# A change to a kernel

A Trainium2 kernel in raw Bass. Each change is traced through the code before it is run; then its result is given, and at the end why.

## The inputs

From the reference program:

~~~python
D_MODEL = 2048
BATCH = 1
SEQ = 256
DEPTH = 1
MIX_WIDTH = D_MODEL
SSM_WIDTH = MIX_WIDTH // 2
SSM_GROUP = 16
SSM_GROUPS = SSM_WIDTH // SSM_GROUP
SSM_STATE = 64
DT_MIN = 1e-3
DT_MAX = 1e-1
QK_NOPE_DIM = 128
QK_ROPE_DIM = 64
V_HEAD_DIM = 128
MLA_WIDTH = MIX_WIDTH - SSM_WIDTH
MLA_HEADS = MLA_WIDTH // V_HEAD_DIM
Q_LORA_RANK = D_MODEL // 4
KV_LORA_RANK = D_MODEL // 8
ROPE_THETA = 10000.0
Q_BLOCK = 128
IN_WIDTH = SSM_WIDTH + Q_LORA_RANK + KV_LORA_RANK + QK_ROPE_DIM
D_FF = ((8 * D_MODEL // 3 + 255) // 256) * 256
CONV_WIDTH = 3
RMS_EPS = 1e-6
_first_inputs = first_inputs
_narrow_inputs = first_inputs
CHUNK = 64
HEAD_DIM = 64
D_SSD = D_MODEL
D_RWKV = D_MODEL
D_MIX = D_SSD + D_RWKV
SSD_HEADS = D_SSD // HEAD_DIM
SSD_GROUPS = 4
SSD_HPG = SSD_HEADS // SSD_GROUPS
SSD_STATE = 128
CONV_WIDTH_2 = 4
D_XBC = D_SSD + 2 * SSD_GROUPS * SSD_STATE
RWKV_HEADS = D_RWKV // HEAD_DIM
DECAY_LORA = 96
AAA_LORA = 96
GATE_LORA = 256
GATED_NORM_EPS = 1e-5
def setup_inputs(seed=0):
    out = dict(first_inputs(seed))
    for name, value in second_inputs(seed + 1).items():
        if name != "x":
            out[name + "_2"] = value
    return out
def setup_inputs(seed=0):
    import zlib
    import numpy as np
    out = dict(_drawn_inputs(seed))
    spreads = {}
    factors = {}
    for name, (base, spread) in spreads.items():
        noise = np.random.default_rng([zlib.crc32(name.encode()), seed]).standard_normal(out[name].shape)
        drawn = base * np.exp(spread * noise) if base else spread * noise
        out[name] = __import__('jax').numpy.asarray(drawn.astype(out[name].dtype))
    for name, factor in factors.items():
        out[name] = (out[name] * factor).astype(out[name].dtype)
    return out
~~~

## The kernel

This version passes the check below. Parts that the changes do not touch are left out, as marked.

~~~python
import math
from contextlib import ExitStack
import numpy as np
import concourse.bass as bass
from concourse import mybir
F32 = mybir.dt.float32
F32R = mybir.dt.float32r
I32 = mybir.dt.int32
ALU = mybir.AluOpType
ACT = mybir.ActivationFunctionType
X = mybir.AxisListType.X
MUL, ADD, SUB, MAX, MIN = ALU.mult, ALU.add, ALU.subtract, ALU.max, ALU.min
T = 256
TH = 128
# ... lines 15 to 20 left out
SCRATCH = 1024
BASE = SCRATCH + 128
NTOT = 57040
NARENA = NTOT - RAW * SLOT - 2 * CUT * PIECE
# ... lines 25 to 31 stand in the diff
            ("norm1_g_2", 16), ("dw0", 24), ("dw1", 24), ("dw2", 24), ("dw3", 24),
            ("ssd_conv_b_2", 24), ("ssd_norm_g_2", 16), ("mu_r", 16), ("mu_k", 16), ("mu_v", 16),
            ("mu_wd", 1), ("mu_ad", 1), ("mu_gd", 2), ("rwkv_w0_2", 16), ("rwkv_a0_2", 16),
            ("rwkv_k_k_2", 16), ("rwkv_k_a_2", 16), ("rwkv_r_k_2", 16), ("rwkv_gn_w_2", 16),
# ... lines 36 to 67 left out
    def wait_ge(self, sem, value):
        if value > self.seen.get(sem.name, 0):
            self.seen[sem.name] = value
            self.e.wait_ge(sem, value)
# ... lines 72 to 121 left out
    for _ in g:
        next(g, None)
        yield
def timed(*items):
    n = 0
    for begin, g in items:
        while n < begin:
            n += 1
            yield
        for _ in g:
            n += 1
            yield
AFTER, PAIRS, ROUNDS, STEPS = 24, 56, 20, 100
def second_mixer(main, block, tail, after, *early):
    def heads(e):
        return timed(*((PAIRS + ROUNDS * b + 5 * e, chain(block(2 * b + e, 0), block(2 * b + e, 1))) for b in range(8)))
# ... lines 138 to 144 stand in the diff
    outs = timed(*((OPEN + 6 * c + 9, output(c)) for c in range(8)))
    run(mix((main, 1), (pairs[0], 1), (pairs[1], 1), (ahead, 1), (outs, 1), (setup, 1)))
SHARED = (1, 3, 6, 9, 11, 13)
CLOSING = PAIRS + 8 * ROUNDS + 12
def last_mixer(main, quad, turn, norm, *more):
    quads = [timed(*((8 * j + 4 * p, quad(2 * j + p)) for j in range(4))) for p in range(2)]
    norms = timed(*((36 + 3 * g, norm(g)) for g in range(4)))
    run(mix(*((g, 1) for g in more), (main, 1), (quads[0], 1), (quads[1], 1), (timed((3, turn)), 1), (norms, 1)))
def run(*gens):
    for g in gens:
        for _ in g:
            pass
class Weights:
    def __init__(self, d):
        self.d, self.loads, self.pieces, self.ends, self.tiles = d, [], [], {}, 0
        self.whole, self.cutting, self.place = set(), [], {}
    def load(self, src, n, whole=False):
# ... lines 162 to 176 left out
        self.t0, self.nt, self.k0, self.step, self.wide, self.whole = t0, nt, k0, step, wide, whole
# ... lines 178 to 236 left out
def program(nc, d, out):
    with ExitStack() as ctx:
# ... lines 239 to 251 left out
        top = [0]
        def alloc(*shape, dt=F32):
            n = int(np.prod(shape))
            o = top[0]
            top[0] += (n + 7) // 8 * 8
            assert top[0] <= NARENA, top[0]
            return shaped(at(o, n, dt), shape)
        def within(o, *shape, dt=F32):
            return shaped(at(o, int(np.prod(shape)), dt), shape)
        raw = at(NARENA, RAW * SLOT)
        cut = [at(NARENA + RAW * SLOT + 2 * c * PIECE, 2 * PIECE, F32R) for c in range(CUT)]
# ... lines 263 to 277 left out
        s5_pe, s5_v, s5_a, s5_g = (signal(f"s5_{e}") for e in ("pe", "dve", "act", "pool"))
# ... lines 279 to 302 left out
        def C(name, a=0, b=None):
            o, n = CST_AT[name]
            return cst[:, o + a:o + (n if b is None else b)]
# ... lines 306 to 311 left out
        ident, ones, blk = C("ident"), C("ones"), C("blk")
# ... lines 313 to 317 left out
        base = top[0]
        hno = top[0]
# ... lines 320 to 326 left out
        s5 = {n: alloc(32) for n in ("dt", "mag", "phi", "kf", "r", "sn", "cs", "sh", "ar", "ai", "den",
                                     "zr", "zi", "t1", "t2", "are", "mag2")}
        Cz = [alloc(32, 32) for _ in range(2)]
        Bw = [alloc(8, 128) for _ in range(2)]
        xsq = within(top[0], 16, T)
        Bw1 = [alloc(8, 128) for _ in range(2)]
        Cz1 = [alloc(32, 32) for _ in range(2)]
        K0 = alloc(8, 128)
        tabs = [[alloc(NB, TH) for _ in range(2)] for _ in range(2)]
# ... lines 336 to 346 stand in the diff
        cqn = within(hno2, 4, T)
        ckn = within(hno2 + 2048, 2, T)
        kz = within(hno2 + 3072, 2, T)
        pt2 = [(within(hno2 + 512 * n, T), within(hno2 + 512 * n + T, T)) for n in range(4)]
        y = u
        wzo = top[0]
        wz = [tuple(alloc(2, 2, TH) for _ in range(3)) for _ in range(2)]
        aB = [within(wzo, 32, 32), within(wzo + 1024, 32, 32)]
        t1_, t2_ = within(wzo + 2048, 32, 16), within(wzo + 2560, 32, 16)
        qn, kn = hn[:, 0:8, :], hn[:, 8:16, :]
        qpo = top[0]
        qp = alloc(4, T)
        Bc = [within(qpo, 32, 16), within(qpo + 512, 32, 16)]
        o = h[:, 8:16, :]
        vt = h[:, 0:8, :].rearrange("p (a b) c -> p a (b c)", a=2)
        pos = within(qpo, T)
        pf_ = within(qpo + T, 2 * T)
# ... lines 364 to 371 left out
        top[0] = ffo + 2 * 22 * T
        cvs = [alloc(2, T) for _ in range(4)]
        sums = [alloc(T) for _ in range(4)]
        top[0] = ffo + 2 * 22 * T
# ... lines 376 to 379 left out
        top[0] = ffo
# ... lines 381 to 412 left out
        m3, bm, s32 = C("m3"), C("bm"), C("s32")
# ... lines 414 to 425 left out
        top[0] = mark
        z = alloc(16, T)
        assert top[0] <= bufo + 2 * 2560
        top[0] = bufo + 3 * 2560
# ... lines 430 to 509 left out
        def square_of(N, i):
            if N in N_ssd:
                return (*sqb, spare, rl)[i]
            return xsq[:, i, :] if N is N_attn else (xb3 if N is N_two else sqb)[(N.q0 + i) % 2]
        def total_of(N):
            return sqb if N is N_mla else (spare, xb3[2])
# ... lines 516 to 519 left out
        def weight_of(N, i):
            return w12[:, i:i + 1] if N is N_two else W(N.weight[0], N.weight[1] + i)
# ... lines 522 to 524 left out
            return raw[:, r * SLOT + o:r * SLOT + o + n], (ld_raw[r], 16 * (i // RAW + 1))
        def hi_of(j):
            return cut[weights.place[j] % CUT][:, 0:weights.pieces[j][2]]
        def lo_of(j):
# ... lines 529 to 535 stand in the diff
            e = math.floor(math.log2(rest))
            q_ = math.floor(rest / 2.0 ** (e - bits + 1)) * 2.0 ** (e - bits + 1)
            PC.append(q_)
            rest -= q_
        PC.append(float(np.float32(rest)))
        scale = float((128 + 64) ** -0.5)
        def tensor_program(pe):
            def linear(L, rhs, ready, *begin, free=(), done=None):
                for w in begin:
                    pe.wait_ge(*w)
                for what, t, kc, at_ in L.walk():
# ... lines 547 to 552 left out
                    elif what == "tile" and n >= len(L.banks):
# ... lines 554 to 593 left out
            def add_total(N):
                pe.wait_ge(*(mla_g if N is N_mla else glu_g)["sum", 7])
                pe.matmul(banks[N.bank][:, 0:T], ones, total_of(N)[0], start=True, stop=True).then_inc(
                    *sum_pe((N.id,)))
            def add_sums(*Ns):
                for N in Ns:
                    pe.wait_ge(*norm_g["add", N.q0 + 15])
                    pe.matmul(banks[N.bank][:, 0:T], ones, SUMMED[N.id], start=True, stop=True).then_inc(
# ... lines 602 to 645 left out
            def s5_pair(c, p):
# ... lines 647 to 800 left out
            def solve(b):
                for e in range(2):
                    pe.wait_ge(*wkv_v["prep", 2 * b + e])
                for j in range(4):
                    hf, i = j // 2, 2 * b + j % 2
                    for e in range(2):
                        R = HALVES[e]
# ... lines 808 to 941 left out
            def turn_dt():
                R = slice(96, 128)
# ... lines 944 to 1044 left out
        def vector_program(v):
# ... lines 1046 to 1091 left out
            def low(N):
# ... lines 1093 to 1106 left out
            def both_rates(*ready):
# ... lines 1108 to 1120 left out
                v.reciprocal(ms, rl).then_inc(*norm_v(("rm",)))
                yield
                v.wait_ge(*norm_v["rm"])
# ... lines 1124 to 1165 left out
            def sincos(sig, ang, kf, r, cs, sh, act, name):
                v.tensor_scalar(kf, ang, 1.0 / (2 * math.pi), MAGIC, MUL, ADD).then_inc(*sig())
                v.wait_ge(*sig.last)
                v.tensor_scalar(kf, kf, MAGIC, None, SUB).then_inc(*sig())
                v.wait_ge(*sig.last)
                v.scalar_tensor_tensor(out=r, in0=kf, scalar=-PC[0], in1=ang, op0=MUL, op1=ADD).then_inc(*sig())
                for c in PC[1:]:
                    v.wait_ge(*sig.last)
                    v.scalar_tensor_tensor(out=r, in0=kf, scalar=-c, in1=r, op0=MUL, op1=ADD).then_inc(*sig())
                v.wait_ge(*sig.last)
                v.tensor_scalar(r, r, 3.1415925, -3.1415925, MIN, MAX).then_inc(*sig((name, "angle")))
# ... lines 1177 to 1180 left out
                v.tensor_scalar(cs, sh, -2.0, 1.0, MUL, ADD).then_inc(*sig((name, "cos")))
            def s5_first():
                k = s5
                v.wait_ge(*s5_a["dt"])
                v.tensor_tensor(k["t1"], WR("lr"), k["dt"], MUL).then_inc(*s5_v(("lrdt",)))
                v.tensor_tensor(k["phi"], WR("li"), k["dt"], MUL).then_inc(*s5_v(("phi",)))
            def s5_params():
                k = s5
                v.wait_ge(*s5_v["phi"])
                yield from sincos(s5_v, k["phi"], k["kf"], k["r"], k["cs"], k["sh"], s5_a, "phi")
                v.wait_ge(*s5_v.last)
                v.wait_ge(*s5_a["mag"])
                v.tensor_tensor(k["are"], k["mag"], k["cs"], MUL).then_inc(*s5_v())
                v.tensor_tensor(k["ai"], k["mag"], k["sn"], MUL).then_inc(*s5_v())
                v.tensor_tensor(k["mag2"], k["mag"], k["mag"], MUL).then_inc(*s5_v(("a",)))
                v.wait_ge(*s5_v.last)
                v.tensor_scalar(k["ar"], k["are"], -1.0, None, ADD).then_inc(*s5_v())
                v.tensor_tensor(k["den"], WR("lr"), WR("lr"), MUL).then_inc(*s5_v())
                v.tensor_tensor(k["t1"], WR("li"), WR("li"), MUL).then_inc(*s5_v())
                v.wait_ge(*s5_v.last)
                v.tensor_tensor(k["den"], k["den"], k["t1"], ADD).then_inc(*s5_v())
# ... lines 1202 to 1205 left out
                v.tensor_tensor(k["t1"], k["ar"], WR("lr"), MUL).then_inc(*s5_v())
                v.tensor_tensor(k["t2"], k["ai"], WR("li"), MUL).then_inc(*s5_v())
                v.wait_ge(*s5_v.last)
                v.tensor_tensor(k["t1"], k["t1"], k["t2"], ADD).then_inc(*s5_v())
                v.wait_ge(*s5_v.last)
                v.tensor_tensor(k["zr"], k["t1"], k["den"], MUL).then_inc(*s5_v())
                v.wait_ge(*s5_v.last)
                v.tensor_tensor(k["t1"], k["ai"], WR("lr"), MUL).then_inc(*s5_v())
                v.tensor_tensor(k["t2"], k["ar"], WR("li"), MUL).then_inc(*s5_v())
                v.wait_ge(*s5_v.last)
                v.tensor_tensor(k["t1"], k["t1"], k["t2"], SUB).then_inc(*s5_v())
                v.wait_ge(*s5_v.last)
                v.tensor_tensor(k["zi"], k["t1"], k["den"], MUL).then_inc(*s5_v())
# ... lines 1219 to 1222 left out
            def s5_ab():
# ... lines 1224 to 1233 left out
                v.tensor_tensor(t1_, t1_, t2_, SUB).then_inc(*s5_v(("ab", 1)))
                v.tensor_tensor(t3, Bc[0], aim, MUL).then_inc(*s5_v())
# ... lines 1236 to 1241 left out
                v.tensor_tensor(t3, t3, t2_, ADD).then_inc(*s5_v(("ab",)))
                v.wait_ge(*s5_v["ab"])
                v.tensor_tensor(t2_, Cc[0], ni, MUL).then_inc(*s5_v())
                v.tensor_tensor(Ch[0], Cc[0], zr, MUL).then_inc(*s5_v())
                yield
                v.tensor_tensor(Ch[1], Cc[1], nr, MUL).then_inc(*s5_v(("c", 1)))
                v.wait_ge(*s5_v["c", 1])
                v.tensor_tensor(Ch[1], Ch[1], t2_, ADD).then_inc(*s5_v(("c", 2)))
                v.wait_ge(*s5_a["ab"])
                v.tensor_tensor(t1_, Cc[1], ni, MUL).then_inc(*s5_v(("c", 3)))
                yield
                v.wait_ge(*s5_v["c", 3])
                v.tensor_tensor(Ch[0], Ch[0], t1_, ADD).then_inc(*s5_v(("cz",)))
                v.wait_ge(*s5_v["cz"])
# ... lines 1256 to 1258 left out
                v.tensor_tensor(t3, Ch[1], are, MUL).then_inc(*s5_v())
                v.wait_ge(*s5_v["c", 4])
                v.tensor_tensor(t1_, t1_, t2_, ADD).then_inc(*s5_v(("c", 5)))
                v.wait_ge(*s5_v["c", 5])
                v.tensor_tensor(t2_, Ch[0], aim, MUL).then_inc(*s5_v(("c", 6)))
# ... lines 1264 to 1283 stand in the diff
                                banks[4][:, 0:256].rearrange("p (c o) -> p c o", c=8).unsqueeze(2).broadcast_to(
# ... lines 1285 to 1337 stand in the diff
                wa, wb, wc = wz[k % 2]
                cb, sb_ = (tabs[c % 2][n][:, 2 * p:2 * p + 2, :].unsqueeze(2).broadcast_to([128, 2, 2, TH])
# ... lines 1340 to 1347 stand in the diff
                v.tensor_tensor(wb, bk, sb_, MUL).then_inc(*s5_v(("bu", k)))
                yield
                v.wait_ge(*s5_g["c1", k])
                for r in range(2):
                    for e in range(2):
                        j = 4 * c + 2 * p + e
                        mg = s5["mag2"][:, j:j + 1].broadcast_to([128, TH])
# ... lines 1355 to 1361 left out
                v.wait_ge(*s5_g["c", k])
                v.tensor_tensor(wa[:, :, 0, :], wb[:, :, 0, :], wc[:, :, 1, :], SUB).then_inc(*s5_v(("st", k)))
                yield
            def s5_output(c):
                v.wait_ge(*s5_pe["y", 2 * c + 1])
                if c:
                    v.wait_ge(*s5_a["y", c - 1])
# ... lines 1369 to 1373 left out
            def angles():
                v.wait_ge(ld_pos, 16)
                v.tensor_copy(pos, posi[:, 0:2 * T:2]).then_inc(*mla_v())
                v.wait_ge(*mla_v.last)
                v.tensor_scalar(pos, pos, C("ifr"), None, MUL).then_inc(*mla_v())
                v.wait_ge(*mla_v.last)
                yield from sincos(mla_v, pos, ak, ar_, csn, ash, mla_a, "rope")
                yield
# ... lines 1382 to 1390 left out
            def head(i):
# ... lines 1392 to 1398 left out
                v.scalar_tensor_tensor(out=sa[:, 0:n], in0=banks[b][:, 0:n], scalar=-scale,
                                       in1=C("zc", 128 - 128 * hf, 256), op0=MUL, op1=SUB).then_inc(*mla_v())
# ... lines 1401 to 1408 left out
            def mla():
# ... lines 1410 to 1415 left out
                def turn_q(t):
                    if t == 0:
                        norm_rate(N_kv)
                    elif t == 2:
                        rope(0, kpe)
                        v.wait_ge(*mla_v.last)
                        for e in range(2):
                            v.tensor_scalar(kz[:, e, :], kpe, C("kp", e, e + 1), None, MUL).then_inc(
# ... lines 1424 to 1486 left out
            def small(t):
                raw_shift(L_sm, t, bank_of(L_sm, t))
                if t == 0:
                    R = slice(96, 128)
# ... lines 1491 to 1497 left out
            def steps_dt():
                R = slice(96, 128)
# ... lines 1500 to 1536 left out
                v.tensor_tensor_scan(cs_[R, :], C("ones", 0, 1)[R, :].broadcast_to([32, T]), p, 0.0, MUL,
                                     ADD).then_inc(*dt_v(("cs",)))
# ... lines 1539 to 1552 left out
                v.tensor_tensor_scan(s3, C("rm"), s1, 0.0, MUL, ADD).then_inc(*wkv_v(("cum", i)))
# ... lines 1554 to 1612 left out
            def block(i, hf):
# ... lines 1614 to 1642 left out
                for e in range(2):
                    R = HALVES[e]
# ... lines 1645 to 1649 left out
                for c in range(4):
                    R, sn = HALVES[0], sbd[2 * e_ + (c + 1) % 2]
# ... lines 1652 to 1737 left out
                    v.tensor_tensor(cbm[:, g, 0:256], b[:, 0:256], C("cm"), MUL).then_inc(*ssd_v())
                    v.tensor_tensor(cbm[:, g, 256:384], b[:, 256:384], C("cm", 0, 128), MUL).then_inc(
                        *ssd_v(("cb", g)))
# ... lines 1741 to 1752 left out
            def quad(q):
                yield
                for i in (2 * q, 2 * q + 1):
# ... lines 1756 to 1760 left out
                    for e in range(2):
                        hd, x = 2 * i + e, e * T
                        v.tensor_scalar(w[:, e, 0:256], b[:, x:x + T], csT[:, 0, hd:hd + 1], 0.0, SUB, MIN).then_inc(
# ... lines 1764 to 1767 left out
                for i in (2 * q, 2 * q + 1):
# ... lines 1769 to 1771 left out
                    v.tensor_tensor(w, w, cbm[:, i // 4, :].unsqueeze(1).broadcast_to([128, 2, 384]), MUL).then_inc(
# ... lines 1773 to 1785 left out
            def halves_of_y():
                for n in range(2):
                    for i in range(8 * n, 8 * n + 8, 2):
                        v.wait_ge(*ssd_a["vv", i])
                        v.tensor_tensor(vvr[:, 1, i, :], yl[:, i, :], vvr[:, 0, i, :].bitcast(F32), SUB).then_inc(
# ... lines 1791 to 1809 left out
            def setup():
                yield from s5_params()
                ab = s5_ab()
                next(ab)
                factors()
                yield
# ... lines 1816 to 1827 stand in the diff
            for i in range(16):
                v.wait_ge(ld_x[i // 4], 16)
                low(N_attn)(i)
# ... lines 1831 to 1834 left out
            first_mixer(chain(first_layer(), paired(mla()), flight(head, 16, 4), paired(mla_out())), setup(),
                        s5_pair, s5_tables, s5_output)
# ... lines 1837 to 1839 left out
            gates = Lag(L_glu, glu, low(N_ssm))
            run(linear(L_glu, gates))
            gates.tail()
            out = Lag(L_out2, rated(N_ssm, "ssm", L_out2), lambda t: None, low(N_ffn))
# ... lines 1844 to 1889 left out
        def scalar_program(a):
            cuts = [0]
            def cut_to(j):
                while cuts[0] < min(j, len(weights.pieces)):
# ... lines 1894 to 1901 left out
                    a.activation(hi_of(k), src, ACT.Copy).then_inc(*hi_a(("hi", k)))
# ... lines 1903 to 1910 left out
            def square(N, i, *ready):
# ... lines 1912 to 1924 left out
                a.activation(square_of(N, i), N.chunks[i], ACT.Square).then_inc(*norm_a(("sq", q)))
            def high(N, i):
                a.activation(N.outs[i][0], N.chunks[i], ACT.Copy, scale=weight_of(N, i)).then_inc(
# ... lines 1928 to 1938 left out
            def norm_highs(N):
                for i in range(N.nk):
                    if isinstance(N.outs[i], tuple):
                        a.wait_ge(*norm_v["x", N.x0 + i])
                        a.activation(N.outs[i][0], xb3[(N.x0 + i) % 3], ACT.Copy).then_inc(*norm_a(("hi", N.x0 + i)))
            def copy_out(dst, bank, L, t, *name):
                a.wait_ge(*lin_pe["tile", L.number(t)])
                a.activation(dst, banks[bank][:, 0:T], ACT.Copy).then_inc(*ev_a(name))
            def s5_params():
                k = s5
                a.activation(k["dt"], WR("ldt"), ACT.Exp).then_inc(*s5_a(("dt",)))
                a.wait_ge(*s5_v["lrdt"])
                a.activation(k["mag"], k["t1"], ACT.Exp).then_inc(*s5_a(("mag",)))
            def first_squares():
                k = s5
                for n in range(5):
                    if n == 1:
                        a.wait_ge(*s5_v["phi", "angle"])
                        a.activation(k["sn"], k["r"], ACT.Sin).then_inc(*s5_a())
                        a.activation(k["sh"], k["r"], ACT.Sin, scale=0.5).then_inc(*s5_a(("phi", "half")))
                    else:
                        for i in range(4 * max(n - 1, 0), 4 * max(n - 1, 0) + 4):
                            a.activation(xsq[:, i, :], h[:, i, :], ACT.Square).then_inc(
                                *norm_a(("sq", N_attn.q0 + i)))
                    yield
            def weighted_x():
                for i in range(16):
                    a.wait_ge(*norm_a["sq", N_attn.q0 + i])
                    a.wait_ge(*norm_v["lo", N_attn.x0 + i])
                    a.activation(h[:, i, :], h[:, i, :], ACT.Copy, scale=W("attn_norm_w", i)).then_inc(
                        *norm_a(("xw", i)))
                    if i % 6 == 5:
                        yield
                yield
            def blocks(pairs, name):
                for dst, src in pairs:
                    for e, R in enumerate(HALVES):
                        a.activation(dst[R, :, 16 * e:16 * e + 16], src[R, :, :], ACT.Copy).then_inc(
                            *s5_a(*([(name,)] if dst is pairs[-1][0] and e else [])))
            def s5_ab():
                a.wait_ge(*s5_g["zero", 0])
# ... lines 1980 to 1982 left out
            def s5_transposed():
                for r in range(2):
                    for n in range(2):
                        a.wait_ge(*s5_pe["abT", r, n])
                        a.activation(Bw1[r][:, 4 * n:4 * n + 4, :].rearrange("p a b -> p (a b)"),
                                     banks[4 + 2 * r + n][:, :], ACT.Copy).then_inc(*s5_a(("abT", r, n)))
                yield
            def s5_cz():
                a.wait_ge(*s5_v["cz"])
                blocks(((Cz[0], Ch[0]), (Cz[1], Ch[1])), "cz")
                yield
            def s5_ca():
                a.wait_ge(*s5_g["zero", 1])
                a.wait_ge(*s5_v["ca"])
                blocks(((Cz1[0], t1_), (Cz1[1], t3)), "ca")
                yield
            def s5_output(c):
                a.wait_ge(*s5_v["s", c])
# ... lines 2001 to 2026 stand in the diff
                yield
                yield
                yield
                a.wait_ge(*mla_v["rope", "angle"])
                a.activation(ssn, ar_, ACT.Sin).then_inc(*mla_a())
                a.activation(ash, ar_, ACT.Sin, scale=0.5).then_inc(*mla_a(("rope", "half")))
                yield
            def head(i):
# ... lines 2035 to 2039 left out
                a.activation(sa[:, 0:n], sa[:, 0:n], ACT.Exp, bias=s4[:, 0:1], scale=-1.0,
# ... lines 2041 to 2045 left out
                a.activation(dg4[i % 4], ident, ACT.Copy, scale=s4[:, 3:4]).then_inc(*mla_a(("dg", i)))
# ... lines 2047 to 2051 left out
                a.activation(sb_[:, 0:n], banks[b][:, 0:n], ACT.Copy).then_inc(*mla_a(("pT", i)))
                yield
                a.wait_ge(*mla_pe["o", i])
                a.activation(o[:, hd, hf * 128:(hf + 1) * 128], banks[b][:, 0:128], ACT.Copy).then_inc(
                    *mla_a(("o", i)))
            def mla():
# ... lines 2058 to 2071 left out
                for hf in range(2):
                    for n in range(2):
                        a.wait_ge(*lin_pe["uv", hf, n])
                        a.activation(vt[:, hf, n * 512:(n + 1) * 512], banks[n][:, :], ACT.Copy).then_inc(
                            *ev_a(("v", hf, n)))
                    yield
            def mla_out():
# ... lines 2079 to 2088 left out
                def cut_y(t):
                    if t < 14 and t % 2:
                        a.wait_ge(*s5_a["y", t // 2])
                        a.activation(hnr[:, 0, t // 2, :], y[:, t // 2, :], ACT.Copy).then_inc(*glu_a(("yhi", t // 2)))
                yield from linear(L_out, cut_y)
            def squaring(L, *key):
                Ns, key = key[0], key[1:]
                def chunk(t):
                    for N in Ns:
                        square(N, t, res_v[(*key, t)])
                    if Ns[0] is N_last and t in SHARED:
                        a.wait_ge(*norm_a.last)
                        a.activation(h[:, t, :], h[:, t, :], ACT.Copy, scale=W("norm_f_g_2", t)).then_inc(
# ... lines 2102 to 2110 left out
            def conv(t):
# ... lines 2112 to 2117 left out
                a.activation(s, sums[t % 4], ACT.Identity, bias=W("ffn_conv_b", j + 44 * val),
                             scale=W("cw2", j + 44 * val)).then_inc(*ffn_a(("id", t)))
# ... lines 2120 to 2175 left out
            def steps_dt():
                R = slice(96, 128)
# ... lines 2178 to 2191 left out
            def prep(i):
# ... lines 2193 to 2205 left out
                a.activation(pb[:, :, 1:33], s3.rearrange("p (a b) -> p a b", b=32), ACT.Exp,
                             scale=-math.exp(-0.5)).then_inc(*wkv_a())
# ... lines 2208 to 2223 left out
            def block(i, hf):
# ... lines 2225 to 2247 left out
                for c in range(4):
                    R, sn = HALVES[1], sbd[2 * e_ + (c + 1) % 2]
# ... lines 2250 to 2272 left out
            def convolved(L, dst):
                def weighted(t):
# ... lines 2275 to 2279 left out
                    a.activation(cvb[t % 2], shp[t % 2], ACT.Identity, bias=W("ssd_conv_b_2", t),
                                 scale=W("dw3", t)).then_inc(*ssd_a(("id", t)))
# ... lines 2282 to 2329 left out
            def halves_of_y():
                a.wait_ge(ld_y, 16)
                for n in range(2):
                    a.wait_ge(*lin_pe["piece", L_z.place[15, 8 * n + 7][0]])
                    for i in range(8 * n, 8 * n + 8):
                        a.activation(vvr[:, 0, i, :], yl[:, i, :], ACT.Copy).then_inc(*ssd_a(("vv", i)))
# ... lines 2336 to 2356 left out
                high(N_attn, i)
                if i == 7:
                    cut_to(1)
# ... lines 2360 to 2367 stand in the diff
            a.activation(hnr[:, 0, 7, :], y[:, 7, :], ACT.Copy).then_inc(*glu_a(("yhi", 7)))
            def glu(t):
                a.wait_ge(*lin_pe["tile", L_glu.number(t)])
                if t >= 2:
                    a.wait_ge(*glu_v["y2", t - 2])
                a.activation(sqb[t % 2], banks[t % 4][:, 0:T], ACT.Sigmoid, bias=W("ssm_b_glu", t)).then_inc(
# ... lines 2374 to 2427 left out
            a.activation(rl, banks[5][:, 0:T], ACT.Copy).then_inc(*last_a(("rate",)))
        def pool_program(g):
            def linear(L, done=None):
                for what, t, kc, at_ in L.walk():
                    if what == "done" and done:
                        done(t)
                    elif what == "step":
                        yield
            def norm(N):
                for i in range(N.nk):
                    if isinstance(N.outs[i], tuple) and N.on_pool(i):
                        x = N.x0 + i
# ... lines 2440 to 2464 stand in the diff
                sb_ = tabs[c % 2][1][:, 2 * p:2 * p + 2, :].unsqueeze(2).broadcast_to([128, 2, 2, TH])
                yield
                g.wait_ge(*s5_v["bu", k])
                g.tensor_tensor(wc[:, :, 0, :], wa[:, :, 0, :], wb[:, :, 1, :], ADD).then_inc(*s5_g())
                g.tensor_tensor(wc[:, :, 1, :], wa[:, :, 1, :], wb[:, :, 0, :], SUB).then_inc(*s5_g(("c1", k)))
# ... lines 2470 to 2476 stand in the diff
                g.wait_ge(*s5_g["c", k])
                g.tensor_tensor(wa[:, :, 1, :], wb[:, :, 1, :], wc[:, :, 0, :], ADD).then_inc(*s5_g(("st", k)))
                yield
# ... lines 2480 to 2509 left out
            def cut_y(t):
                if t < 14 and t % 2:
                    g.wait_ge(*glu_a["yhi", t // 2])
                    g.tensor_tensor(hnr[:, 1, t // 2, :], y[:, t // 2, :], hnr[:, 0, t // 2, :].bitcast(F32),
                                    SUB).then_inc(*glu_g(("ylo", t // 2)))
# ... lines 2515 to 2517 left out
            def conv(t):
                if t % 2:
# ... lines 2520 to 2526 left out
                    g.tensor_tensor(far[:, 1, j % 22, :], s[:, 1, :], far[:, 0, j % 22, :].bitcast(F32), SUB).then_inc(*ffn_g(("lo", j)))
            def gate_up(t):
                if t % 2:
                    j = t // 2
                    g.wait_ge(*ffn_a["hi2", j])
                    g.tensor_tensor(far[:, 1, j % 22, :], cvs2[j % 4], far[:, 0, j % 22, :].bitcast(F32), SUB).then_inc(*ffn_g(("lo2", j)))
            def small(t):
                if t > 1:
                    g.wait_ge(*wkv_a["gd", t - 2])
                    g.tensor_tensor(gdr[:, 1, t - 2, :], scr[5], gdr[:, 0, t - 2, :].bitcast(F32), SUB).then_inc(
                        *wkv_g(("gd", t - 2)))
            def solve(b):
# ... lines 2539 to 2545 left out
                for r in range(31):
# ... lines 2547 to 2549 left out
                    g.tensor_tensor(prod, XB[:, r + 1:32, r:r + 1].broadcast_to([128, n, r + 1]),
                                    XX[:, r:r + 1, 0:r + 1].broadcast_to([128, n, r + 1]), MUL).then_inc(*wkv_g())
# ... lines 2552 to 2556 left out
            def main():
                yield from linear(L_sm, small)
                for b in range(8):
                    if b == 0:
                        g.wait_ge(*norm_v["lo", N_two.x0 + 15])
                        for q in (XA, *gt, *bkx, *sbd):
                            g.memset(q, 0.0).then_inc(*wkv_g(*([("zero",)] if q is sbd[-1] else [])))
# ... lines 2564 to 2578 left out
            def after(b):
                yield from flight(lambda i: iter(range(7)), 2, 2)
                yield
                yield from solve(b)
            for q in (*Cz, *aB):
                g.memset(q, 0.0).then_inc(*s5_g(*([("zero", 0)] if q is aB[1] else [])))
            g.wait_ge(*norm_pe["sq", N_attn.q0 + 15])
# ... lines 2586 to 2592 stand in the diff
            def glu(t):
                g.wait_ge(*glu_v["y2", t])
                sum_squares(glu_g, N_ssm, t)
            run(linear(L_glu, glu))
# ... lines 2597 to 2602 left out
            for i in range(1, 16, 2):
                g.wait_ge(*ssd_a["vv", i])
                g.tensor_tensor(vvr[:, 1, i, :], yl[:, i, :], vvr[:, 0, i, :].bitcast(F32), SUB).then_inc(
# ... lines 2606 to 2616 left out
        def sync_program(s):
# ... lines 2618 to 2639 left out
            for r in range(2):
                s.dma_start(Cc[r], d[("cre", "cim")[r]]).then_inc(ld_c[r], 16)
# ... lines 2642 to 2677 left out
def constants():
    c = np.zeros((128, NCST), np.float32)
    def put(name, v):
        o, n = CST_AT[name]
        c[:, o:o + n] = v
# ... lines 2683 to 2692 left out
    put("perm", perm)
# ... lines 2694 to 2696 left out
    put("m3", np.concatenate([incl, strict, incl], 1))
    put("s32", (p[:, None] % 32) < np.arange(32)[None])
    put("bm", same)
    put("bm4", p[:, None] // 32 == np.arange(4)[None])
    zc = np.zeros((128, 256), np.float32)
    zc[:, 128:] = np.where(p[None] <= p[:, None], 0.0, np.finfo(np.float32).min)
    put("zc", zc)
    cm = np.ones((128, 256))
    cm[:, 0:128] = p[:, None] <= p[None]
    put("cm", cm)
    put("kp", np.stack([p < 64, p >= 64], 1))
# ... lines 2708 to 2713 stand in the diff
    return np.ascontiguousarray(w.reshape(K // 128, 128, N // M, M).transpose(2, 1, 0, 3)).reshape(
        N // M, 128, K // 128 * M)
def layout(x):
# ... lines 2717 to 2723 left out
    def put(name, v):
        o, n = VEC_AT[name]
        vec[:, o:o + n] = v
# ... lines 2727 to 2817 left out
~~~

## The check

Each version is built for the chip and then run in the instruction-level simulator with its race detector on. The run must end, and the outputs must be finite and agree with the reference within bounds. A version can fail by a data race, a semaphore race, a deadlock, NaN or inf, wrong values, a read of memory that it has not written, or a refusal by the build. The simulator fills memory that was never written with NaN and refuses most reads of bytes that still belong to an earlier tile. The race detector takes semaphore waits and drains, with what follows from them, as order. Queue order serves between TensorE's matmuls and transposes, except in the row-tile case below; on another engine it does not order a compute instruction's write after an earlier compute instruction's read, whatever the distance. It also counts as data races, when nothing orders them, two engines on one PSUM bank and 32-partition quadrant, reads included; two matmuls from different row tiles of one tiling mode into one bank and quadrant; and two Pool instructions in which different Q7 cores both read or both write the same 16 partitions, the cores being counted from each operand's start partition. A wait on an engine's compute instruction covers its earlier compute instructions. Most reads of SBUF or PSUM bytes last written under another tensor's name are refused, padding included.

## Change 1, to the kernel above

~~~diff
--- before.py
+++ after.py
@@ -25,7 +25,10 @@
 HALVES = (slice(0, 64), slice(64, 128))
 NB = 4
 CST_COLS = [("ident", 128), ("ones", 128), ("blk", 128), ("perm", 128), ("m3", 384), ("s32", 32),
-            ("bm", 128), ("bm4", 4), ("zc", 256), ("cm", 256), ("kp", 2), ("ifr", 1), ("rm", 256)]
+            ("bm", 128), ("bm4", 4), ("zc", 256), ("cm", 256), ("kp", 2), ("ifr", 1), ("rm", 256),
+            ("ramp", 128), ("magic", 1)]
+MAGIC = 12582912.0
+TURN = 6.283185
 VEC_COLS = [("attn_norm_w", 16), ("mla_q_norm_w", 4), ("mla_kv_norm_w", 2), ("ssm_out_norm_w", 8),
             ("mla_out_norm_w", 8), ("ffn_norm_w", 16), ("cw0", 88), ("cw1", 88), ("cw2", 88),
             ("ffn_conv_b", 88), ("final_norm_w", 16), ("ssm_d", 8), ("ssm_b_glu", 8),
@@ -138,7 +141,7 @@
     tails = timed(*((PAIRS + ROUNDS * (i // 2 + 1) + 5 * (i % 2), tail(i)) for i in range(16)))
     afters = timed(*((AFTER + ROUNDS * b, after(b)) for b in range(8)))
     run(mix((main, 5), (heads(0), 1), (heads(1), 1), (tails, 1), (afters, 1), *((g, 1) for g in early)))
-OPEN = 17
+OPEN = 14
 def first_mixer(main, setup, pair, tables, output):
     pairs = [timed(*((OPEN + 6 * c + 3 * p, pair(c, p)) for c in range(8))) for p in range(2)]
     ahead = timed(*((OPEN + 6 * c + 1, tables(c + 1)) for c in range(7)))
@@ -336,11 +339,8 @@
         o_ = top[0]
         bT = [cq.rearrange("p a (b c) -> p (a b) c", c=32), within(o_ - 1024, 32, 32)]
         Ch = [within(o_ - 2048, 32, 16), within(o_ - 1536, 32, 16)]
-        pwc, pws = alloc(8, 32), alloc(8, 32)
-        t3 = within(top[0], 32, 16)
-        tmpA, tmpB = alloc(NB, 64), alloc(NB, 64)
-        low_cs, low_sn = alloc(32, 16), alloc(32, 16)
-        Cc = [low_cs, low_sn]
+        t3 = alloc(32, 16)
+        Cc = [alloc(32, 16) for _ in range(2)]
         dg4 = [alloc(128) for _ in range(4)]
         hn = within(hno, 16, T)
         hno2 = hno + 4096
@@ -529,7 +529,6 @@
             return cut[weights.place[j] % CUT][:, PIECE:PIECE + weights.pieces[j][2]]
         def nrhs(kc):
             return hnr[:, :, kc, :]
-        MAGIC = 12582912.0
         PC = []
         rest = 2 * math.pi
         for bits in (8, 8, 10):
@@ -1264,20 +1263,15 @@
                 yield
                 v.wait_ge(*s5_v["c", 6])
                 v.tensor_tensor(t3, t3, t2_, SUB).then_inc(*s5_v(("ca",)))
-            def s5_powers():
+            def s5_turns():
                 k = s5
-                v.tensor_copy(pwc[:, 0, :], k["cs"]).then_inc(*s5_v())
-                v.tensor_copy(pws[:, 0, :], k["sn"]).then_inc(*s5_v())
-                for n in range(7):
-                    v.wait_ge(*s5_v.last)
-                    v.tensor_tensor(k["t1"], pwc[:, n, :], pwc[:, n, :], MUL).then_inc(*s5_v())
-                    v.tensor_tensor(k["t2"], pws[:, n, :], pws[:, n, :], MUL).then_inc(*s5_v())
-                    v.wait_ge(*s5_v.last)
-                    v.tensor_tensor(pwc[:, n + 1, :], k["t1"], k["t2"], SUB).then_inc(*s5_v())
-                    v.scalar_tensor_tensor(out=pws[:, n + 1, :], in0=pwc[:, n, :], scalar=2.0, in1=pws[:, n, :],
-                                           op0=MUL, op1=MUL).then_inc(*s5_v(("pw", n + 1)))
-                    if n in (2, 6):
-                        yield
+                v.wait_ge(*s5_v["phi", "angle"])
+                v.tensor_scalar(k["kf"], k["r"], 1.0 / math.pi, MAGIC, MUL, ADD).then_inc(*s5_v())
+                v.wait_ge(*s5_v.last)
+                v.tensor_scalar(k["kf"], k["kf"], MAGIC, None, SUB).then_inc(*s5_v())
+                v.wait_ge(*s5_v.last)
+                v.scalar_tensor_tensor(out=k["kf"], in0=k["r"], scalar=1.0 / math.pi, in1=k["kf"], op0=MUL,
+                                       op1=SUB).then_inc(*s5_v(("turns",)))
             def s5_k0():
                 v.wait_ge(*s5_pe["k0"])
                 v.tensor_tensor(K0.rearrange("p c (q o) -> p c q o", q=4),
@@ -1285,53 +1279,12 @@
                                     [128, 8, 4, 32]),
                                 C("bm4").unsqueeze(1).unsqueeze(3).broadcast_to([128, 8, 4, 32]), MUL).then_inc(
                     *s5_v(("k0",)))
-            def s5_low():
-                v.wait_ge(*s5_v["pw", 7])
-                v.wait_ge(*s5_v["c", 3])
-                v.wait_ge(*s5_a["ca"])
-                v.memset(low_cs[:, :, 0:1], 1.0).then_inc(*s5_v())
-                v.memset(low_sn[:, :, 0:1], 0.0).then_inc(*s5_v())
-                for lv in range(4):
-                    n = 1 << lv
-                    ecb = pwc[:, lv + 1, :].unsqueeze(2).broadcast_to([128, 32, n])
-                    esb = pws[:, lv + 1, :].unsqueeze(2).broadcast_to([128, 32, n])
-                    a, b = low_cs[:, :, 0:n], low_sn[:, :, 0:n]
-                    co, si = low_cs[:, :, n:2 * n], low_sn[:, :, n:2 * n]
-                    ta, tb = (q.rearrange("p a b -> p (a b)")[:, 0:32 * n].rearrange("p (g n) -> p g n", g=32)
-                              for q in (tmpA, tmpB))
-                    v.wait_ge(*s5_v.last)
-                    v.tensor_tensor(co, a, ecb, MUL).then_inc(*s5_v())
-                    v.tensor_tensor(ta, b, esb, MUL).then_inc(*s5_v())
-                    v.tensor_tensor(si, b, ecb, MUL).then_inc(*s5_v())
-                    v.tensor_tensor(tb, a, esb, MUL).then_inc(*s5_v())
-                    v.wait_ge(*s5_v.last)
-                    v.tensor_tensor(si, si, tb, ADD).then_inc(*s5_v())
-                    v.tensor_tensor(co, co, ta, SUB).then_inc(*s5_v(*([("low",)] if lv == 3 else [])))
-                    if lv:
-                        yield
             def s5_tables(c):
                 tc, tsn = tabs[c % 2]
-                G = slice(NB * c, NB * c + NB)
-                v.wait_ge(*s5_v["low"])
-                if c >= 2:
-                    v.wait_ge(*s5_g["c", 2 * c - 3])
-                for lv in range(4, 7):
-                    n = 1 << lv
-                    ecb = pwc[:, lv + 1, G].unsqueeze(2).broadcast_to([128, NB, n])
-                    esb = pws[:, lv + 1, G].unsqueeze(2).broadcast_to([128, NB, n])
-                    a, b = (low_cs[:, G, :], low_sn[:, G, :]) if lv == 4 else (tc[:, :, 0:n], None)
-                    co = tc[:, :, n:2 * n]
-                    v.wait_ge(*s5_v.last)
-                    if lv > 4:
-                        v.wait_ge(*s5_a["low", c])
-                    v.tensor_tensor(co, a, ecb, MUL).then_inc(*s5_v())
-                    if lv == 4:
-                        v.tensor_tensor(tmpA[:, :, 0:n], b, esb, MUL).then_inc(*s5_v())
-                    else:
-                        v.wait_ge(*s5_a["ta", c, lv])
-                    v.wait_ge(*s5_v.last)
-                    v.tensor_tensor(co, co, tmpA[:, :, 0:n], SUB).then_inc(*s5_v(("co", c, lv)))
-                    yield
+                v.wait_ge(*s5_a["whole", c])
+                v.scalar_tensor_tensor(out=tc, in0=tsn, scalar=MAGIC, in1=tc, op0=SUB, op1=SUB).then_inc(
+                    *s5_v(("part", c)))
+                yield
             def s5_pair(c, p):
                 k = 2 * c + p
                 bk = b45.rearrange("p (j x) -> p j x", j=2)[:, :, 0:T].rearrange("p j (r t) -> p j r t", r=2)
@@ -1340,8 +1293,7 @@
                            for n in range(2))
                 yield
                 v.wait_ge(*s5_pe["bu", k])
-                v.wait_ge(*s5_v["co", c, 6])
-                v.wait_ge(*s5_g["si", c, 6])
+                v.wait_ge(*s5_a["tab", c])
                 if k >= 2:
                     v.wait_ge(*s5_pe["y", k - 2])
                 v.tensor_tensor(wa, bk, cb, MUL).then_inc(*s5_v())
@@ -1816,12 +1768,10 @@
                 yield from rate(N_attn)
                 next(ab)
                 yield from ab
-                yield from s5_powers()
+                s5_turns()
                 s5_k0()
-                yield from s5_low()
+                yield
                 yield from s5_tables(0)
-                yield
-                yield
                 yield from angles()
             v.wait_ge(ld_vec, 16)
             s5_first()
@@ -2001,26 +1951,30 @@
                 a.activation(y[:, c, :], spare, ACT.Gelu_apprx_tanh).then_inc(*s5_a(("y", c)))
                 yield
             def s5_tables(c):
-                a.wait_ge(*s5_v["low"])
-                if c == 1:
+                tc, tsn = tabs[c % 2]
+                a.wait_ge(*s5_v["turns"])
+                if c == 0:
+                    a.wait_ge(*s5_v["ca"])
+                    a.wait_ge(*s5_a["cz"])
+                elif c == 1:
                     a.wait_ge(*s5_v["k0"])
-                if c >= 2:
+                else:
                     a.wait_ge(*s5_v["b", 2 * c - 3])
                     a.wait_ge(*s5_g["c", 2 * c - 3])
-                for q, low_ in zip(tabs[c % 2], (low_cs, low_sn)):
-                    a.activation(q[:, :, 0:16], low_[:, NB * c:NB * c + NB, :], ACT.Copy).then_inc(
-                        *s5_a(*([("low", c)] if low_ is low_sn else [])))
-                yield
-                for lv in (5, 6):
-                    n = 1 << lv
-                    a.wait_ge(*s5_v["co", c, lv - 1])
-                    a.wait_ge(*s5_g["si", c, lv - 1])
-                    a.wait_ge(*s5_a["low", c])
-                    for e in range(NB):
-                        a.activation(tmpA[:, e, 0:n], tabs[c % 2][1][:, e, 0:n], ACT.Copy,
-                                     scale=pws[:, lv + 1, NB * c + e:NB * c + e + 1]).then_inc(
-                            *s5_a(*([("ta", c, lv)] if e == NB - 1 else [])))
-                    yield
+                for e in range(NB):
+                    a.activation(tc[:, e, :], C("ramp"), ACT.Copy,
+                                 scale=s5["kf"][:, NB * c + e:NB * c + e + 1]).then_inc(*s5_a())
+                a.wait_ge(*s5_a.last)
+                a.activation(tsn, tc, ACT.Identity, bias=C("magic")).then_inc(*s5_a(("whole", c)))
+                yield
+                a.wait_ge(*s5_v["part", c])
+                a.activation(tsn, tc, ACT.Sin, scale=-TURN).then_inc(*s5_a())
+                a.activation(tc, tc, ACT.Sin, scale=TURN / 2).then_inc(*s5_a())
+                a.wait_ge(*s5_a.last)
+                a.activation(tc, tc, ACT.Square).then_inc(*s5_a())
+                a.wait_ge(*s5_a.last)
+                a.activation(tc, tc, ACT.Identity, scale=-2.0, bias=ones[:, 0:1]).then_inc(*s5_a(("tab", c)))
+                yield
             def angles():
                 a.wait_ge(*s5_v["ab"])
                 a.dma_start(posi, d["pos"].partition_broadcast(128)).then_inc(ld_pos, 16)
@@ -2360,8 +2314,8 @@
             cut_to(CUT - 1)
             a.wait_ge(ld_cst, 16)
             setup = timed((0, first_squares()), (5, rate(N_attn)), (7, s5_ab()), (9, s5_transposed()), (10, s5_cz()),
-                          (11, s5_ca()), (12, weighted_x()), (15, s5_tables(0)),
-                          (18, angles()))
+                          (11, s5_ca()), (12, s5_tables(0)), (14, weighted_x()),
+                          (17, angles()))
             first_mixer(chain(linear(L_in, lambda t: None), paired(mla()), flight(head, 16, 4), paired(mla_out())),
                         setup, lambda c, p: iter(range(6)), s5_tables, s5_output)
             a.wait_ge(*s5_a["y", 7])
@@ -2440,25 +2394,6 @@
                         g.wait_ge(*norm_a["hi", x])
                         g.tensor_tensor(N.outs[i][1], xb3[x % 3], N.outs[i][0].bitcast(F32), SUB).then_inc(
                             *norm_g(("lo", x)))
-            def s5_tables(c):
-                tc, tsn = tabs[c % 2]
-                G = slice(NB * c, NB * c + NB)
-                g.wait_ge(*(s5_v["b", 2 * c - 3] if c >= 2 else s5_v["k0"] if c else s5_v["low"]))
-                for lv in range(4, 7):
-                    n = 1 << lv
-                    ecb = pwc[:, lv + 1, G].unsqueeze(2).broadcast_to([128, NB, n])
-                    esb = pws[:, lv + 1, G].unsqueeze(2).broadcast_to([128, NB, n])
-                    a, b = (low_cs[:, G, :], low_sn[:, G, :]) if lv == 4 else (tc[:, :, 0:n], tsn[:, :, 0:n])
-                    si = tsn[:, :, n:2 * n]
-                    if lv > 4:
-                        g.wait_ge(*s5_a["low", c])
-                        g.wait_ge(*s5_v["co", c, lv - 1])
-                    g.wait_ge(*s5_g.last)
-                    g.tensor_tensor(si, b, ecb, MUL).then_inc(*s5_g())
-                    g.tensor_tensor(tmpB[:, :, 0:n], a, esb, MUL).then_inc(*s5_g())
-                    g.wait_ge(*s5_g.last)
-                    g.tensor_tensor(si, si, tmpB[:, :, 0:n], ADD).then_inc(*s5_g(("si", c, lv)))
-                    yield
             def s5_pair(c, p):
                 k = 2 * c + p
                 wa, wb, wc = wz[k % 2]
@@ -2470,7 +2405,7 @@
                 yield
                 yield
                 g.wait_ge(*s5_v["sc", k])
-                g.wait_ge(*s5_g["si", c, 6])
+                g.wait_ge(*s5_a["tab", c])
                 g.tensor_tensor(wc, wa, sb_, MUL).then_inc(*s5_g(("c", k)))
                 yield
                 g.wait_ge(*s5_v["b", k])
@@ -2586,7 +2521,7 @@
             for q in Cz1:
                 g.memset(q, 0.0).then_inc(*s5_g(*([("zero", 1)] if q is Cz1[1] else [])))
             first_mixer(chain(linear(L_in), paired(mla()), flight(head, 16, 4), paired(mla_out())),
-                        timed((15, s5_tables(0))), s5_pair, s5_tables, lambda c: iter(range(1)))
+                        iter(()), s5_pair, lambda c: iter(range(2)), lambda c: iter(range(1)))
             g.wait_ge(*glu_a["yhi", 7])
             g.tensor_tensor(hnr[:, 1, 7, :], y[:, 7, :], hnr[:, 0, 7, :].bitcast(F32), SUB).then_inc(
                 *glu_g(("ylo", 7)))
@@ -2708,6 +2643,8 @@
     fr = np.float32(10000.0) ** (-np.arange(0, 64, 2, dtype=np.float32) / np.float32(64))
     put("ifr", fr.astype(np.float32)[p % 32][:, None])
     put("rm", (np.arange(256) % 32 != 0)[None])
+    put("ramp", (np.arange(128) - 64)[None])
+    put("magic", MAGIC)
     return c
 def tiles(w, M=128):
     K, N = w.shape
~~~

### Trace

1. Hunks in order.
- Constants gain "ramp" (128 columns) and "magic" (1). `MAGIC` and `TURN` become globals.
- `OPEN` goes from 17 to 14, which moves all pairs, tables and outputs.
- Arena: `pwc`, `pws`, `tmpA`, `tmpB`, `low_cs` and `low_sn` go. `t3` and `Cc` get their own space.
- Vector: `s5_powers` and `s5_low` are replaced by `s5_turns`. `s5_tables` becomes one instruction. The pair waits for `s5_a["tab", c]`.
- Vector setup: fewer yields before `angles()`.
- Scalar: `s5_tables` now builds whole tables in two steps. Its setup times are 12, 14 and 17.
- Pool: `s5_tables` goes, and the pair waits for `tab`.
- `constants()` puts the two new columns.

2. Space. The removed block took 2·256 + 2·256 + 2·512 = 2048 words per partition. The new one takes 3·512 = 1536. The constants add 129 words. The first layer's total shrinks, but the second layer's areas start 128 words higher and leave 136 of `NARENA`, so the arena assert is nearer and still holds.

3. Is the arithmetic right? `kf` is r/π minus its nearest whole number, the turns per table step of 2φ. The old tables used `pwc[:, lv + 1]`, also starting at 2φ. Table entry t is now (t−64)·kf turns rather than t·kf. The same tables rotate the input (`bk` times `cb`, `sb_`) and turn the scanned result back, and a constant phase cancels there as long as the scan starts at zero; its call is left out. With x = ramp·kf, `part` gives round(x) − x, within ±0.5. `Sin` with scale −TURN then gives sin 2πx. Half the angle, squared, times −2 plus 1 gives the cosine. Arguments stay within 3.1415925. Values hold.

4. Operands. `C("magic")` and `ones[:, 0:1]` are [128,1] biases, and `s5["kf"][:, j:j+1]` is a [128,1] scale. ScalarE takes such pointer operands from SBUF. `ld_cst` is waited for before the scalar mixer. All legal.

5. Do the table(0) writes hit live data? `Ch` starts at `o_ - 2048`, the place of `tabs[0]`. Readers are the `cz` copies and the vector products up to `ca`. Scalar waits `s5_v["ca"]` and `s5_a["cz"]`, which closes it. `bT[1]` lies on `tabs[1]`, and c == 1 waits `s5_v["k0"]`, as the scalar engine's old write there did.

6. Reuse at c ≥ 2. Table c overwrites the one read by pairs 2c−4 and 2c−3. Scalar waits `s5_v["b", 2c-3]` and `s5_g["c", 2c-3]`. For c = 2 that is b[1] and c[1]. Vector's write of `tc` follows `whole`, which follows both. The scalar sines follow `part`. No race appears there.

7. `kf` in `s5_turns`: its earlier readers in `sincos` lie before `("phi", "angle")`, which is waited for. Each later step waits `.last`. Ordered.

8. Now the queue order in the new schedule. In `timed`, an item with begin n runs its first piece on step n, counted from 0. The mixer takes main, pairs[0], pairs[1], ahead, outs, setup, each with weight 1. The body of `mix` is left out; weight 1 is read as one step per round, in list order.

9. Where does vector reach `angles()`? Let r be the round in which `ab` ends with `ca`. The old code bounds r. After `ca`, `s5_powers` yields twice (r, r+1), `s5_low` three times (r+2 to r+4), then `s5_tables(0)` issues lv 4, 5, 6 in r+5, r+6, r+7. Old pair(0,0) opened in round 17, and in round 18 vector itself waited `s5_v["co", 0, 6]`. Setup comes after the pairs in a round, so for the passing kernel not to block on itself, r+7 ≤ 17 and r ≤ 10.

10. New vector setup: `s5_turns()`, `s5_k0()` and a yield fall in round r. `s5_tables(0)` is in round r+1. `angles()` is in r+2 ≤ 12. Its first line is `v.wait_ge(ld_pos, 16)`. In the old code this was round r+10 ≤ 20.

11. Who raises `ld_pos`? In the printed lines only the scalar queue: `a.dma_start(posi, ...).then_inc(ld_pos, 16)`, in scalar `angles()`. The new scalar setup has tables(0) in rounds 12 and 13, `weighted_x` with three yields in 14, 15 and 16, and `(17, angles())`. So the DMA is issued in round 17 at the earliest.

12. Vector stopping in round 12 is harmless only if scalar can reach round 17 without newer vector work. Does it? `ahead` holds `(OPEN + 6 * c + 1, tables(c + 1))`, so tables(1) starts in round 15. Scalar round 15 waits `turns` and `k0`, both issued by vector in round r, and issues `whole` for c = 1. Scalar round 16 waits `s5_v["part", 1]`. Vector issues `part` for c = 1 in its round 15, behind the `ld_pos` wait of round 12 or earlier.

13. The cycle: vector waits for `ld_pos`. The DMA that raises it stands on the scalar queue behind the wait for `part` 1. That `part` stands on the vector queue behind the `ld_pos` wait. Could `s5_v` reach the value otherwise? Only vector raises it, and it is blocked. Could the order of generators within a round save it? No: rounds 16 and 17 differ on scalar, and rounds 12 and 15 on vector.

14. Was this cycle in the old code? The old DMA was issued in scalar round 18 and the old tables(1) wait for `co` was in round 19. The DMA was ahead of it, and vector's wait came around round 20. The change reversed both relations, so the old pass gives no cover.

15. Remaining: pair(0,0) in vector round 15 waits `tab` 0, issued in scalar round 13 after vector `part` 0 in round r+1 ≤ 11. Pool no longer touches tables and its `tab` waits follow the same path. `weighted_x` moves two rounds later; its consumers are left out.

16. Weighing: values, space and buffer reuse hold on the printed lines. The cross-queue cycle depends on no timing of the hardware, only on issue order. The forecast is a run that stops with vector at `ld_pos` and scalar at `part` 1. The doubt left is the unseen body of `mix`.

Verdict before the run: it deadlocks (chance of passing: 12 in 100).

### Result

The version deadlocked.

~~~text
DeadlockException: Deadlock detected!
simulate(): machine quiescent with 27 timeline(s) still parked — deadlock:
  core 0 I-22173: parked on SemWait { wait: SyncWait { sync_type: semaphore, id: 153, ant_name: Some("ld_pos"), wait_mode: sem_ge_imm, wait_value: Some(16), wait_reg: None }, receive_overhead_ns: 7 }
  core 0 I-28658: parked on SemWait { wait: SyncWait { sync_type: semaphore, id: 112, ant_name: Some("s5_dve"), wait_mode: sem_ge_imm, wait_value: Some(55), wait_reg: None }, receive_overhead_ns: 8 }
[cut]
~~~

## Trying a fix

Step 13 found this fault: vector is parked on `ld_pos` 16 while its DMA sits behind scalar's `part` 1 wait, likely the cut message's `s5_dve` 55. Seven vector yields restore the old distance to scalar `angles()`; moving only the DMA would leave the `("rope", "half")` exchange too early.

~~~diff
--- before.py
+++ after.py
@@ -1773,4 +1773,6 @@
                 yield
                 yield from s5_tables(0)
+                for _ in range(7):
+                    yield
                 yield from angles()
             v.wait_ge(ld_vec, 16)
~~~

Vector `angles()` moves from round r+2 to r+9, against r+10 before the change; scalar `angles()` moved from 18 to 17, so their distance is the old one. `part` 1 in round 15 should now precede the `ld_pos` wait, and scalar finishes the rope sines in round 20, before `tables(2)` in 21. No space or count changes. Left-out yields, the later `weighted_x` and a race hidden by the deadlock remain as risks. Chance of passing: 77 in 100.

The patched version passed the check.

The run confirms that seven yields end the deadlock; it was a simulator run, not one on a chip. The patch cures the cycle and keeps every hunk, but gives up seven of the eight rounds by which vector `angles()` had come earlier. Two points rest on left-out lines and no run tested them: that `s5_dve` 55 is `part` 1, and that moving only the DMA would fail at "half". Whether fewer than seven yields would do was not run either.

## Why change 1 failed

The rule is that two in-order instruction streams stop for good when each stands at a wait whose increment is queued behind the other's wait. It comes from the code's issue order and from the DMA page of the Trainium skill, by which a DMA's semaphore wait is made on the issuing sequencer before dispatch. A chip would therefore hang as well (not run). Before the change the DMA trigger stood ahead of Scalar's wait for the next table.

The trace in hindsight. The forecast was right, and by the cause reported. Steps 9 to 13 decided it; their rounds recount correctly, and so does r+10 for the old code.

One side remark is false. Step 15 says "Pool no longer touches tables", but Pool's `s5_pair` still reads `sb_ = tabs[c % 2][1]`; its writes are gone.

Step 8 guessed the left-out body of `mix`, and step 9's bound on r rests on it. The parked `ld_pos` wait and the pass of the patched version both fit that guess. Step 3 relied on the left-out scan call. The patched version keeps the tables, so its pass clears their values and reuse in the simulator.

To carry over. When a change to a hand-timed interleaving moves generators to other rounds, list for each engine the new issue order of every cross-engine wait and increment, DMA triggers included. Then check that no cycle of waits closes through two or more queues, that is, one in which the increment for each wait is queued behind the next wait of the cycle.
